# Prompt attention phase: new PSUM bank assignment for turned probabilities and interleaved gate tiles, with the first key turn of the sample phase moved earlier

A Trainium2 kernel in raw Bass, reviewed for correctness before it was run.

## The reference

~~~python
import jax, jax.numpy as jnp
from jax import lax
import numpy as np
D_MODEL = 1024
BATCH = 1
SEQ = 256
DEPTH = 2
DEC_BATCH = 8
DEC_SEQ = 16
PAST_LEN = 512
CHUNK = 64
Q_BLOCK = 128
HEAD_DIM = 64
H_SB = 6
H_FOX = 6
H_DSA = 6
MIX_W = 6 * 64
IDX_HEADS = 4
IDX_DIM = 64
TOPK_MAX = 256
N_BRANCH = 3
D_FF = 2816
ROPE_THETA = 10000.0
EPS = 1e-6
FFN_RES = 0.5
N_MOD = 9
N_NORM = 6
SPLIT_SIZES = (3 * MIX_W, 3 * MIX_W, H_FOX, 3 * MIX_W, IDX_HEADS * IDX_DIM, IDX_DIM, IDX_HEADS, N_BRANCH * D_MODEL)
N_IN = 9 * MIX_W + H_FOX + IDX_HEADS * IDX_DIM + IDX_DIM + IDX_HEADS + N_BRANCH * D_MODEL
kernel_name = 'hybrid_streaming_sb_fox_dsa_step'
def rmsnorm(x, g):
    xf = x.astype(jnp.float32)
    y = xf * lax.rsqrt(jnp.mean(xf * xf, axis=-1, keepdims=True) + EPS)
    return (y * g.astype(jnp.float32)).astype(x.dtype)
def rotary(x, pos):
    half = x.shape[-1] // 2
    inv_freq = ROPE_THETA ** (-jnp.arange(half, dtype=jnp.float32) / half)
    ang = pos.astype(jnp.float32)[:, None] * inv_freq[None, :]
    cos = jnp.cos(ang)[None, :, None, :]
    sin = jnp.sin(ang)[None, :, None, :]
    xf = x.astype(jnp.float32)
    x1, x2 = xf[..., :half], xf[..., half:]
    return jnp.concatenate([x1 * cos - x2 * sin, x1 * sin + x2 * cos], axis=-1).astype(x.dtype)
def block_map(fn, q_args, q_pos):
    tq = q_pos.shape[0]
    qb = min(Q_BLOCK, tq)
    nb = tq // qb
    def split(a):
        return jnp.moveaxis(a.reshape(a.shape[0], nb, qb, *a.shape[2:]), 1, 0)
    xs = tuple(split(a) for a in q_args) + (q_pos.reshape(nb, qb),)
    out = lax.map(lambda args: fn(*args), xs)
    out = jnp.moveaxis(out, 0, 1)
    return out.reshape(out.shape[0], tq, *out.shape[3:])
def stick_breaking_attention(q, k, v, q_pos, k_pos):
    scale = HEAD_DIM ** -0.5
    def block(qb_, qp):
        z = jnp.einsum('bqhd,bkhd->bhqk', qb_, k).astype(jnp.float32) * scale
        mask = k_pos[None, :] < qp[:, None]
        log_keep = jnp.where(mask, jax.nn.log_sigmoid(-z), 0.0)
        suffix = lax.cumsum(log_keep, axis=3, reverse=True) - log_keep
        a = jnp.where(mask, jnp.exp(jax.nn.log_sigmoid(z) + suffix), 0.0)
        return jnp.einsum('bhqk,bkhd->bqhd', a.astype(v.dtype), v)
    return block_map(block, (q,), q_pos)
def forgetting_attention(q, k, v, g_q, g_k, q_pos, k_pos):
    scale = HEAD_DIM ** -0.5
    g_kt = jnp.swapaxes(g_k, 1, 2)
    def block(qb_, gq, qp):
        s = jnp.einsum('bqhd,bkhd->bhqk', qb_, k).astype(jnp.float32) * scale
        s = s + g_kt[:, :, None, :] - jnp.swapaxes(gq, 1, 2)[:, :, :, None]
        mask = k_pos[None, :] <= qp[:, None]
        p = jax.nn.softmax(jnp.where(mask, s, -jnp.inf), axis=-1)
        return jnp.einsum('bhqk,bkhd->bqhd', p.astype(v.dtype), v)
    return block_map(block, (q, g_q), q_pos)
def dsa_attention(q, k, v, q_idx, w_idx, k_idx, q_pos, k_pos):
    scale = HEAD_DIM ** -0.5
    topk = min(TOPK_MAX, k.shape[1] // 4)
    def block(qb_, qib, wib, qp):
        isc = jnp.einsum('bqhd,bkd->bqhk', qib, k_idx).astype(jnp.float32) * (IDX_DIM ** -0.5)
        isc = jnp.einsum('bqhk,bqh->bqk', jax.nn.relu(isc), wib.astype(jnp.float32)) * (IDX_HEADS ** -0.5)
        allowed = (k_pos[None, :] // CHUNK) <= (qp[:, None] // CHUNK)
        isc = jnp.where(allowed[None], isc, -jnp.inf)
        vals, idx = lax.top_k(isc, topk)
        valid = vals > -jnp.inf
        k_sel = jax.vmap(lambda kb, ib: kb[ib])(k, idx)
        v_sel = jax.vmap(lambda vb, ib: vb[ib])(v, idx)
        s = jnp.einsum('bqhd,bqkhd->bhqk', qb_, k_sel).astype(jnp.float32) * scale
        p = jax.nn.softmax(jnp.where(valid[:, None], s, -jnp.inf), axis=-1)
        return jnp.einsum('bhqk,bqkhd->bqhd', p.astype(v.dtype), v_sel)
    return block_map(block, (q, q_idx, w_idx), q_pos)
def swiglu(h, w_up, w_down):
    g, u = jnp.split(h @ w_up, 2, axis=-1)
    return (jax.nn.silu(g) * u) @ w_down
def token_mixing(h, pos, past, w_in, b_forget, w_branch, w_out):
    b, t, _ = h.shape
    offs = np.cumsum(SPLIT_SIZES)[:-1].tolist()
    qkv_sb, qkv_fox, f_logit, qkv_dsa, q_idx, k_idx, w_idx, gate_logit = jnp.split(h @ w_in, offs, axis=-1)
    q_sb, k_sb, v_sb = (a.reshape(b, t, H_SB, HEAD_DIM) for a in jnp.split(qkv_sb, 3, axis=-1))
    q_fox, k_fox, v_fox = (a.reshape(b, t, H_FOX, HEAD_DIM) for a in jnp.split(qkv_fox, 3, axis=-1))
    q_dsa, k_dsa, v_dsa = (a.reshape(b, t, H_DSA, HEAD_DIM) for a in jnp.split(qkv_dsa, 3, axis=-1))
    log_f = jax.nn.log_sigmoid(f_logit + b_forget)
    q_dsa = rotary(q_dsa, pos)
    k_dsa = rotary(k_dsa, pos)
    q_idx = rotary(q_idx.reshape(b, t, IDX_HEADS, IDX_DIM), pos)
    k_idx = rotary(k_idx[:, :, None, :], pos)[:, :, 0, :]
    new = (k_sb, v_sb, k_fox, v_fox, log_f, k_dsa, v_dsa, k_idx)
    if past is None:
        full = new
        k_pos = pos
    else:
        full = tuple(jnp.concatenate([p_, n_], axis=1) for p_, n_ in zip(past, new))
        k_pos = jnp.concatenate([jnp.arange(past[0].shape[1], dtype=jnp.int32), pos])
    ks_sb, vs_sb, ks_fox, vs_fox, lf_all, ks_dsa, vs_dsa, ks_idx = full
    lf = lf_all.astype(jnp.float32)
    g_all = lax.cumsum(lf, axis=1, reverse=True) - lf
    o_sb = stick_breaking_attention(q_sb, ks_sb, vs_sb, pos, k_pos)
    o_fox = forgetting_attention(q_fox, ks_fox, vs_fox, g_all[:, -t:], g_all, pos, k_pos)
    o_dsa = dsa_attention(q_dsa, ks_dsa, vs_dsa, q_idx, w_idx, ks_idx, pos, k_pos)
    y = jnp.stack([o.reshape(b, t, MIX_W) for o in (o_sb, o_fox, o_dsa)], axis=2)
    y = jnp.einsum('btnc,ncd->btnd', y, w_branch)
    gates = jax.nn.sigmoid(gate_logit.reshape(b, t, N_BRANCH, D_MODEL))
    merged = jnp.sum(gates * y, axis=2)
    return merged @ w_out, new
def trunk(x, c, pos, caches, norm_g, w_ada, b_ada, ffn_w_in, ffn_w_out, w_in, b_forget, w_branch, w_out):
    layer_states = []
    for l in range(DEPTH):
        mod = (jax.nn.silu(c) @ w_ada[l] + b_ada[l]).reshape(c.shape[0], N_MOD, D_MODEL)[:, :, None, :]
        h = rmsnorm(x, norm_g[l, 0]) * (1.0 + mod[:, 1]) + mod[:, 0]
        x = x + FFN_RES * mod[:, 2] * rmsnorm(swiglu(h, ffn_w_in[l, 0], ffn_w_out[l, 0]), norm_g[l, 1])
        h = rmsnorm(x, norm_g[l, 2]) * (1.0 + mod[:, 4]) + mod[:, 3]
        past = None if caches is None else tuple(a[l] for a in caches)
        h, st = token_mixing(h, pos, past, w_in[l], b_forget[l], w_branch[l], w_out[l])
        x = x + mod[:, 5] * rmsnorm(h, norm_g[l, 3])
        h = rmsnorm(x, norm_g[l, 4]) * (1.0 + mod[:, 7]) + mod[:, 6]
        x = x + FFN_RES * mod[:, 8] * rmsnorm(swiglu(h, ffn_w_in[l, 1], ffn_w_out[l, 1]), norm_g[l, 5])
        layer_states.append(st)
    states = tuple(jnp.stack(s, axis=0) for s in zip(*layer_states))
    return x, states
def setup_inputs(seed: int = 0) -> dict:
    key = jax.random.key(seed)
    ks = jax.random.split(key, 21)
    def nrm(k, shape):
        return jax.random.normal(k, shape, dtype=jnp.float32)
    kv_sb = (DEPTH, DEC_BATCH, PAST_LEN, H_SB, HEAD_DIM)
    kv_fox = (DEPTH, DEC_BATCH, PAST_LEN, H_FOX, HEAD_DIM)
    kv_dsa = (DEPTH, DEC_BATCH, PAST_LEN, H_DSA, HEAD_DIM)
    return {
        'x_prompt': nrm(ks[0], (BATCH, SEQ, D_MODEL)),
        'x_sample': nrm(ks[1], (DEC_BATCH, DEC_SEQ, D_MODEL)),
        'cache_sb_k': nrm(ks[2], kv_sb),
        'cache_sb_v': nrm(ks[3], kv_sb),
        'cache_fox_k': nrm(ks[4], kv_fox),
        'cache_fox_v': nrm(ks[5], kv_fox),
        'cache_fox_logf': jax.nn.log_sigmoid(1.0 + 0.5 * nrm(ks[6], (DEPTH, DEC_BATCH, PAST_LEN, H_FOX))),
        'cache_dsa_k': nrm(ks[7], kv_dsa),
        'cache_dsa_v': nrm(ks[8], kv_dsa),
        'cache_dsa_kidx': nrm(ks[9], (DEPTH, DEC_BATCH, PAST_LEN, IDX_DIM)),
        'c_prompt': nrm(ks[10], (BATCH, D_MODEL)),
        'c_sample': nrm(ks[11], (DEC_BATCH, D_MODEL)),
        'norm_g': 1.0 + 0.05 * nrm(ks[12], (DEPTH, N_NORM, D_MODEL)),
        'w_ada': nrm(ks[13], (DEPTH, D_MODEL, N_MOD * D_MODEL)) * (0.5 * D_MODEL ** -0.5),
        'b_ada': 0.02 * nrm(ks[14], (DEPTH, N_MOD * D_MODEL)),
        'ffn_w_in': nrm(ks[15], (DEPTH, 2, D_MODEL, 2 * D_FF)) * D_MODEL ** -0.5,
        'ffn_w_out': nrm(ks[16], (DEPTH, 2, D_FF, D_MODEL)) * D_FF ** -0.5,
        'w_in': nrm(ks[17], (DEPTH, D_MODEL, N_IN)) * D_MODEL ** -0.5,
        'b_forget': 1.0 + 0.1 * nrm(ks[18], (DEPTH, H_FOX)),
        'w_branch': nrm(ks[19], (DEPTH, N_BRANCH, MIX_W, D_MODEL)) * MIX_W ** -0.5,
        'w_out': nrm(ks[20], (DEPTH, D_MODEL, D_MODEL)) * D_MODEL ** -0.5,
    }
def reference(x_prompt, x_sample, cache_sb_k, cache_sb_v, cache_fox_k, cache_fox_v, cache_fox_logf,
              cache_dsa_k, cache_dsa_v, cache_dsa_kidx, c_prompt, c_sample,
              norm_g, w_ada, b_ada, ffn_w_in, ffn_w_out, w_in, b_forget, w_branch, w_out):
    pos_p = jnp.arange(x_prompt.shape[1], dtype=jnp.int32)
    pos_s = cache_sb_k.shape[2] + jnp.arange(x_sample.shape[1], dtype=jnp.int32)
    y_prompt, st_p = trunk(x_prompt, c_prompt, pos_p, None,
                           norm_g, w_ada, b_ada, ffn_w_in, ffn_w_out, w_in, b_forget, w_branch, w_out)
    caches = (cache_sb_k, cache_sb_v, cache_fox_k, cache_fox_v, cache_fox_logf,
              cache_dsa_k, cache_dsa_v, cache_dsa_kidx)
    y_sample, st_s = trunk(x_sample, c_sample, pos_s, caches,
                           norm_g, w_ada, b_ada, ffn_w_in, ffn_w_out, w_in, b_forget, w_branch, w_out)
    sb_k_p, sb_v_p, fox_k_p, fox_v_p, fox_logf_p, dsa_k_p, dsa_v_p, dsa_kidx_p = st_p
    sb_k_s, sb_v_s, fox_k_s, fox_v_s, fox_logf_s, dsa_k_s, dsa_v_s, dsa_kidx_s = st_s
    return (y_prompt, y_sample,
            sb_k_p, sb_v_p, fox_k_p, fox_v_p, fox_logf_p, dsa_k_p, dsa_v_p, dsa_kidx_p,
            sb_k_s, sb_v_s, fox_k_s, fox_v_s, fox_logf_s, dsa_k_s, dsa_v_s, dsa_kidx_s)
_drawn_inputs = setup_inputs
def setup_inputs(seed=0):
    import zlib
    import numpy as np
    out = dict(_drawn_inputs(seed))
    spreads = {}
    factors = {}
    for name, (base, spread) in spreads.items():
        noise = np.random.default_rng([zlib.crc32(name.encode()), seed]).standard_normal(out[name].shape)
        drawn = base * np.exp(spread * noise) if base else spread * noise
        out[name] = __import__('jax').numpy.asarray(drawn.astype(out[name].dtype))
    for name, factor in factors.items():
        out[name] = (out[name] * factor).astype(out[name].dtype)
    return out
~~~

## The kernel before

This version passed the check below.

Parts that the change does not touch are left out, as marked.

~~~python
import concourse.bass as bass
from concourse import mybir
from contextlib import ExitStack, contextmanager
ALU = mybir.AluOpType
ACT = mybir.ActivationFunctionType
AXX = mybir.AxisListType.X
F32 = mybir.dt.float32
BF16 = mybir.dt.bfloat16
P = 128
D = 1024
KD = D // P
NPROMPT = 256
NB = 8
NT = 16
NSAMPLE = NB * NT
T = NPROMPT + NSAMPLE
TT = T // P
DEPTH = 2
PAST = 512
KEYS = PAST + NT
PC = PAST // P
NH = 6
HD = 64
NPAIR = NH // 2
MIX = NH * HD
NBR = 3
SB, FOX, DSA = range(NBR)
IH = 4
FF = 2816
NFF = FF // P
NC = 9
NMOD = 9
EPS = 1e-6
SCALE = HD ** -0.5
TOPK_P = NPROMPT // 4
TOPK_S = KEYS // 4
NEG = -1e30
OUT = -2.0 ** 100
TAKEN = -3e38
COL_QKV = [0, 3 * MIX, 6 * MIX + NH]
COL_F = 6 * MIX
COL_IDX = 9 * MIX + NH
NIDX = IH * HD + HD + IH
COL_GATE = COL_IDX + NIDX
GATE_FIRST = [0, 1, 2]
GATE_INDEX = [3, 4, 5]
GATE_SCORE = [6, 7]
GATE_PROMPT = [[8, 9, 10], [11, 12], [13], [14], [15], [16]]
GATE_FIRST_UNIT = 17
GATE_UNIT = {u: (18 + i // 2, i % 2) for i, u in enumerate((0, 1, 3, 4, 6, 7, 9, 10, 12, 13, 15, 16))}
ROUND_P = {0: 2, 2: 3, 3: 3}
ROUND_S = {0: 1, 1: 2, 3: 2, 4: 2, 6: 2, 7: 3, 9: 3, 10: 2}
GATE_HALVES = len(GATE_UNIT) // 2
PROBS_ACT = True
N_IN, N_OUT, N_PROJ, N_GATE, N_BRANCH, N_WOUT = 11, 8, 10, 8, 4, 2
N_ADA, N_ADA_FIRST = 18, 4
PAIRS = NFF
PLAIN, AHEAD = 2, 2
PLAIN_BANK = (4, 1)
SEVENS = PAIRS - PLAIN
KF = NFF // 2
SLAB = [(0, 6), (6, 5)]
SEVEN_OUT = 3
ADA_PAIR = {(0, 0): (4, 7, 10, 13, 16, 19), (0, 1): (5, 9, 13, 17), (1, 0): (4, 7, 10, 13, 16, 19), (1, 1): ()}
ADA_BASE = {(0, 0): N_ADA_FIRST, (0, 1): N_ADA, (1, 0): N_ADA + N_ADA_FIRST, (1, 1): 2 * N_ADA}
ADA_TILE, ADA_UNIT = (4, 8), range(6)
N_ADA_PROJ = len(ADA_TILE) + len(ADA_UNIT)
COEF_NORM, COEF_GAIN = (1, 2, 3, 4, 5, 6), (2, 3, 3, 5, 6, 6)
R_IN = [0, 0]
R_OUT = [R_IN[0] + N_IN - 1, 0]
R_PROJ = R_OUT[0] + N_OUT
R_GATE = R_PROJ + N_PROJ
R_BRANCH = R_GATE + N_GATE - 1
R_WOUT = R_BRANCH + N_BRANCH
R_IN[1] = R_WOUT + N_WOUT
R_OUT[1] = R_IN[1] + N_IN - 1
RINGS = R_OUT[1] + N_OUT
PROJ = [6, 7, 9, 8, 0, 1, 2, 3, 4, 5]
PLAIN_PROJ = 3
SEVEN_PROJ = N_PROJ - PLAIN_PROJ
PROJ_ORDER = [(0, 0), (1, 0), (0, 1), (0, 2), (1, 1), (1, 2), (2, 0), (2, 1), (2, 2)]
PTILES = len(PROJ_ORDER)
HALF = T // 2
GROUP = [slice(0, HALF), slice(HALF, T)]
PROMPT_PART = [slice(0, HALF), slice(HALF, NPROMPT)]
UNIT = 4
NU = NB * NPAIR // UNIT
NSTEP = NU * NBR
NCACHE = NB * NBR
KBUF, VBUF = 3, 4
def unit_groups(s):
    return [(s // NU * NB + g // NPAIR, g % NPAIR) for g in range(s % NU * UNIT, s % NU * UNIT + UNIT)]
def unit_spans(s):
    out, i = [], 0
    while i < UNIT:
        n, a = unit_groups(s)[i]
        k = min(NPAIR - a, UNIT - i)
        out.append((i, i + k, n % NB, a))
        i += k
    return out
def last_part(s):
    before = [u for u in GATE_UNIT if u < s]
    return GATE_UNIT[max(before)] if before else None
def last_unit(n):
    return divmod(NPAIR * n + NPAIR - 1, UNIT)
assert TOPK_P % 8 == 0 and TOPK_S // 8 == 2 * NB
def program(nc, t):
    with ExitStack() as ctx:
        def sb(name, width):
            return ctx.enter_context(nc.sbuf_tensor(name, [P, width], F32))
        def sem(name):
            return ctx.enter_context(nc.semaphore(name))
        X = sb("X", KD * T)[:, :].rearrange("p (k t) -> p k t", k=KD)
        HR = sb("H", KD * T)
        H = HR[:, :].rearrange("p (k t) -> p k t", k=KD)
        BIG = sb("BIG", 24 * T)
        QR = sb("QR", 12960)
        RING = sb("RING", 2 * 4096)
        QKTR = sb("QKT", NBR * 2 * NPAIR * NPROMPT)
        QKT = QKTR[:, :].rearrange("p (r i a t) -> p r i a t", r=NBR, i=2, a=NPAIR)
        QBLKR = sb("QBLK", NBR * NPAIR * NB * 32)
        QBLK = QBLKR[:, :].rearrange(
            "p (r a b c) -> p r a b c", r=NBR, a=NPAIR, b=NB)
        OTR = sb("OT", NBR * NPAIR * T)
        OT = OTR[:, :].rearrange("p (g t) -> p g t", t=T)
        MOD = [sb(f"MOD{l}", NMOD * KD * NC)[:, :].rearrange("p (m c) -> p m c", c=NC) for l in range(DEPTH)]
        BG = [sb(f"BG{l}", 120) for l in range(DEPTH)]
        MASKR = sb("MASKS", 3 * 2 * NPROMPT)
        MASKS = MASKR[:, :].rearrange("p (r q k) -> p r q k", r=3, q=2)
        IDENT = sb("IDENT", P)
        ONES = sb("ONES", 32)
        MEAN = sb("MEAN", P)
        EPSC = sb("EPSC", 1)
        ROPE = sb("ROPE", TT * 2 * 32)[:, :].rearrange("p (t s d) -> p t s d", t=TT, s=2)
        ZERO = sb("ZERO", KEYS)
        OWN = sb("OWN", P + UNIT * NT)
        OWN_HEAD, OWN_ROW = OWN[:, 0:P], OWN[:, P:P + UNIT * NT]
        MSB = sb("MSB", NT)
        ROWS = sb("ROWS", 2 * NT)
        MFOX = sb("MFOX", NT)
        NORM = sb("NORM", 2 * T)
        RSTD, VAR = NORM[:, 0:T], NORM[:, T:2 * T]
        CT = sb("CT", KD * 32)[:, :].rearrange("p (k c) -> p k c", c=32)
        AR = sb("AR", P)
        DMBR = sb("DMB", KEYS)
        DMB = DMBR[:, 0:2 * NPROMPT].rearrange("p (q k) -> p q k", q=2)
        ST = sb("ST", 64)
        LF = sb("LF", 3 * TT * NH)[:, :].rearrange("p (s t h) -> p s t h", s=3, t=TT)
        BF = sb("BF", DEPTH * NH)
        FREG = sb("FREG", TT * 8)[:, :].rearrange("p (t h) -> p t h", t=TT)
        def big(off, n):
            return BIG[:, off:off + n]
        def qr(off, n):
            return QR[:, off:off + n]
        HID = big(0, NFF * T).rearrange("p (j t) -> p j t", t=T)
        G = big(0, 24 * T).rearrange("p (j t) -> p j t", t=T)
        Y = qr(0, KD * T).rearrange("p (k t) -> p k t", t=T)
        SQ = OTR[:, 0:KD * T].rearrange("p (k t) -> p k t", t=T)
        MG = qr(6144, KD * T).rearrange("p (k t) -> p k t", t=T)
        MGT = qr(9216, T)
        FE = [qr(7680, T), qr(12288, T)]
        FT = qr(6144 + 2 * T, 2 * T).rearrange("p (j t) -> p j t", t=T)
        GU = qr(0, 4 * T).rearrange("p (s c) -> p s c", s=2)
# ... lines 164 to 166 left out
        SW = qr(3072, 6 * 512).rearrange("p (s v k c) -> p s v k c", s=2, v=3, k=KD // 2)
        SO = [[qr(3072 + 1536 * i, 768), qr(3840 + 1536 * i, 768), qr(6144 + 768 * i, 768)] for i in range(2)]
        TO = [QKTR[:, 0:KF * HALF], QBLKR[:, 0:KF * HALF], QKTR[:, KF * HALF:2 * KF * HALF], HR[:, 0:KF * HALF]]
        TO = [x.rearrange("p (k t) -> p k t", t=HALF) for x in TO]
        P1O, U2O, U43O = HR[:, 2112:2304], HR[:, 2304:2496], HR[:, 2496:2880]
        TH = OTR[:, 0:4 * 768].rearrange("p (v k t) -> p v k t", v=4, k=KD // 2)
        ADA = qr(8192, KD * 512).rearrange("p (k w) -> p k w", w=512)
        ADAP = big(5120, KD * 512).rearrange("p (k w) -> p k w", w=512)
        ADA_FIRST = [RING[:, 0:4096], RING[:, 4096:8192], qr(8192, 4096), big(4096, 4096)]
        ADA_FIRST = [a.rearrange("p (k w) -> p k w", w=512) for a in ADA_FIRST]
        BGR = [big(8192 + i * P, P) for i in range(DEPTH)]
        XIN = QKTR[:, 0:KD * 512].rearrange("p (k w) -> p k w", w=512)
        XGATE = QKTR[:, 0:KD * MIX].rearrange("p (k w) -> p k w", w=MIX)
        YOUT = qr(6144, 3072)
        QK = qr(0, NBR * TT * 2 * MIX).rearrange("p (r t c) -> p r t c", r=NBR, t=TT)
        VT = qr(6912, NBR * TT * MIX).rearrange("p (r t c) -> p r t c", r=NBR, t=TT)
        QX = 10368
        GS, GX, LFC = qr(QX, KEYS), qr(QX + KEYS, KEYS), qr(QX + 2 * KEYS, PC * 48)
        RT = QKTR[:, 3072:4608]
        P1P, U2P, U43P = qr(QX + 1248, HALF), qr(QX + 1248 + HALF, HALF), qr(QX + 1248 + T, T)
        TP = [x.rearrange("p (v k c) -> p v k c", v=4, k=KD // 2) for x in (big(1152, 3072), QKTR[:, 0:3072])]
        SH = [RING[:, 4096 * (v // 2) + 3072 + 512 * (v % 2):4096 * (v // 2) + 3584 + 512 * (v % 2)] for v in range(3)]
        SH = [x.rearrange("p (k c) -> p k c", c=P) for x in SH + [RING[:, 7680:8192]]]
        QI2 = qr(QX + 2080, IH * P).rearrange("p (h c) -> p h c", h=IH)
        RL, ISC = qr(QX, 1024), qr(QX + 1024, NPROMPT)
        WK = [RSTD[:, 0:NPROMPT], VAR[:, 0:NPROMPT]]
        KNT = [RING[:, 3072:4096], RING[:, 7168:8192]]
        KNT = [KNT[r // 2][:, (r % 2) * MIX:(r % 2 + 1) * MIX].rearrange("p (g t) -> p g t", t=NT) for r in range(NBR)]
        WKS = RING[:, 7168 + MIX:7168 + MIX + KEYS]
        M8 = ST[:, 56:64]
        IDX = OTR[:, 0:TT * NIDX].rearrange("p (t c) -> p t c", t=TT)
        o = TT * NIDX
        KI2 = OTR[:, o:o + TT * P].rearrange("p (t c) -> p t c", t=TT); o += TT * P
        KIC = OTR[:, o:o + PC * NB * HD].rearrange("p (c w) -> p c w", c=PC); o += PC * NB * HD
        assert o <= NBR * NPAIR * T
        o = 0
        KIT = qr(o, 4 * KEYS).rearrange("p (b k) -> p b k", b=4); o += 4 * KEYS
        QIP = qr(o, IH * P).rearrange("p (h i c) -> p h i c", h=IH, i=4); o += IH * P
        QIT = qr(o, 2 * NPROMPT).rearrange("p (a t) -> p a t", a=2); o += 2 * NPROMPT
        KITP = qr(o, NPROMPT); o += NPROMPT
        assert o <= 6912
        EP, LP = (qr(i * 1536, 1536).rearrange("p (h k) -> p h k", h=NH) for i in (1, 2))
        ZP = [[qr(o, 768).rearrange("p (h k) -> p h k", h=NPAIR) for o in zs] for zs in ((0, 768), (6144, QX + 1536))]
        PTP = qr(3 * 1536, 1536).rearrange("p (h k q) -> p h k q", h=NH, k=2)
        GB = qr(QX, 1536).rearrange("p (h k) -> p h k", h=NH)
        KC = QKTR[:, 0:KBUF * PC * MIX].rearrange("p (s c w) -> p s c w", s=KBUF, c=PC)
        KT = [qr(i * 4608, UNIT * KEYS).rearrange("p (i k) -> p i k", i=UNIT) for i in range(2)]
        VC = [qr(o, PC * MIX).rearrange("p (c w) -> p c w", c=PC) for o in (3072, 10368, 6720, 8256)]
        VN = [qr(2112, MIX), qr(2496, MIX), qr(9792, MIX), MASKR[:, 2 * KEYS:2 * KEYS + MIX]]
        ES = [qr(11904 + i * KEYS, KEYS) for i in range(2)]
        ZS = DMBR[:, :]
        BX = [MASKR[:, i * KEYS:(i + 1) * KEYS] for i in range(2)]
        LS = BX[1]
        HALVES = BX[0].bitcast(BF16)
        PICK = HALVES[:, 0:NB * 2 * NT].rearrange("p (b c) -> p b c", b=NB)
        OUTS = HALVES[:, NB * 2 * NT:NB * 2 * NT + KEYS]
        OU = [NORM[:, (PC + 1) * P:(PC + 2) * P], AR[:, :]]
        PTS = NORM[:, 0:(PC + 1) * P].rearrange("p (c q) -> p c q", q=P)
# ... lines 225 to 230 left out
        PS = ctx.enter_context(nc.psum_tensor("PS", [P, 8, 512], F32))
        g_s = nc.dram_tensor("scr_g_sample", (NB * NH * NT, KEYS), F32, kind="Internal").ap()
        g_p = nc.dram_tensor("scr_g_prompt", (NH, NPROMPT), F32, kind="Internal").ap()
# ... lines 234 to 309 left out
        def _(sp):
# ... lines 311 to 314 left out
            sp.dma_start(BIG[1:NC, 0:D], t["c_sample"]).then_inc(in_c, 16)
            sp.dma_start(IDENT[:, :], t["k_ident"]).then_inc(in_id, 16)
            for l in range(DEPTH):
                sp.dma_start(BGR[l][0:72, :], t["b_ada"][l].rearrange("(m p) -> m p", p=P)).then_inc(bg_full, 16)
# ... lines 319 to 415 left out
            for l in range(DEPTH):
# ... lines 417 to 477 left out
                def load_keys(n):
                    r, b = divmod(n, NB)
                    ck = t[("cache_sb_k", "cache_fox_k", "cache_dsa_k")[r]]
                    if n >= KBUF:
                        u, i = last_unit(n - KBUF)
                        sp.wait_ge(kt_ready, 2 * (l * NSTEP + u) + 1 + i // 3)
                        settle(sp)
                    sp.dma_start(KC[:, n % KBUF, :, :],
                                 ck[l, b].rearrange("(c p) h d -> p c (h d)", p=P)).then_inc(k_full[n % KBUF], 16)
                for n in range(KBUF):
                    load_keys(n)
# ... lines 489 to 514 left out
        def _(pe):
# ... lines 516 to 538 left out
            def mean(q, g):
                pe.wait_ge(sums_copied[g], q + 1)
                pe.matmul(PS[:, 6 + g, 0:HALF], MEAN[:, :], VAR[:, GROUP[g]], start=True, stop=True).then_inc(ms_ready[g], 1)
            def ada_unit(w, bank=6, col=0):
                for k in range(KD):
                    for j in range(4):
                        mm = pe.matmul(PS[32 * j:32 * j + 32, bank, col:col + P], CT[:, k, :], w[:, k, j * P:(j + 1) * P],
                                       start=(k == 0), stop=(k == KD - 1))
                mm.then_inc(acc_ready, 1)
            def ada_turned(a, bank=7):
                pe.wait_ge(ar_ready, a + 1)
                pe.wait_ge(mod_free, a + 1)
                pe.transpose(PS[:, bank, 0:P], AR[:, :], IDENT[:, :]).then_inc(mod_ready, 1)
            def ada_in_turn(a):
                pe.wait_ge(ada_full, 32 * (a - N_ADA_FIRST + 1))
                ada_unit(ADA)
            def swiglu_in(l, f):
# ... lines 556 to 564 left out
                lo, hi = slice(0, 4), slice(4, KD)
                def product(bank, g, a, x):
                    for k in range(4):
                        mm = pe.matmul(PS[:, bank, GROUP[g]], a[:, k, :], x[:, k, :], start=(k == 0), stop=(k == 3))
# ... lines 569 to 608 left out
                for p in range(PLAIN, PAIRS):
# ... lines 610 to 619 left out
                    if not ahead:
                        product(bank, 0, gate[:, lo], H[:, lo, GROUP[0]])
                        product(bank, 1, gate[:, hi], H[:, hi, GROUP[0]]).then_inc(p1_ready, 1)
                    pe.wait_ge(th_ready, 2 * l + f + 1)
                    pe.wait_ge(sw_ready, n + 1)
# ... lines 625 to 629 left out
                    product(bank + 1, 0, sw[:, 0], TH[:, 0])
                    product(bank + 1, 1, up[:, lo], TH[:, 2]).then_inc(prod_ready, 1)
                    product(bank + 2, 0, sw[:, 2], H[:, hi, GROUP[1]])
                    product(bank + 2, 1, up[:, hi], TH[:, 3]).then_inc(gu_ready, 1)
                    if pending is not None:
                        ada_turned(pending)
# ... lines 636 to 643 left out
            def swiglu_out(l, f):
# ... lines 645 to 648 left out
                for mp in range(SEVEN_OUT):
                    n = fn * SEVEN_OUT + mp
                    for half in range(2):
# ... lines 652 to 659 left out
                        first = half == 0
                        def product(bank, a, x):
                            for k in range(kn):
                                mm = pe.matmul(PS[:, bank, 0:HALF], a[:, k, :], x[:, k, :],
# ... lines 664 to 745 left out
            for l in range(DEPTH):
# ... lines 747 to 800 left out
                pe.wait_ge(p_free, l * PTILES + PTILES + 3)
                pe.wait_ge(gate_taken, l * 24 + 3)
                for u in range(SEVEN_PROJ):
                    g = l * SEVEN_PROJ + u
                    full(l, R_PROJ + PLAIN_PROJ + u)
                    w = ring(l, R_PROJ + PLAIN_PROJ + u, KD, MIX)
                    tp = TP[u % 2]
                    def product(bank, half, a, x):
                        for k in range(4):
                            mm = pe.matmul(PS[:, bank, GROUP[half]], a[:, k, :], x[:, k, :], start=(k == 0), stop=(k == 3))
# ... lines 811 to 849 left out
                pe.wait_ge(mod_free, a + 1)
                def gate_tile(n, bank, taken):
                    r = R_GATE + n // 3 - 1
                    if n % 3 == 0:
                        full(l, r)
                    if taken:
                        pe.wait_ge(gate_taken, l * 24 + taken)
                    w = ring(l, r, KD, MIX)
                    for k in range(KD):
# ... lines 859 to 864 left out
                for r in range(NBR):
                    for tt in range(TT):
# ... lines 867 to 873 left out
                        for a in range(NPAIR):
                            mm = pe.transpose(PS[:, 4 + 2 * (n % 2), a * P:(a + 1) * P], QK[:, r, tt, MIX + a * P:MIX + (a + 1) * P], IDENT[:, :])
                        mm.then_inc(k_turned, 1)
                        n += 1
                gate_tile(GATE_INDEX[0], 0, 0)
                pe.wait_ge(q_taken, (l + 1) * NBR * TT)
                pe.wait_ge(k_taken, (l + 1) * NBR * TT)
                pe.wait_ge(dup_ready, l + 1)
                for tt in range(2):
                    pe.wait_ge(it_free, l * 8 + (tt + 1))
                    for a in range(2):
                        pe.transpose(PS[:, 5 + tt, a * P:(a + 1) * P], IDX[:, tt, a * P:(a + 1) * P], IDENT[:, :])
                    pe.transpose(PS[:, 5 + tt, 2 * P:3 * P], KI2[:, tt, :], IDENT[:, :]).then_inc(it_ready, 1)
                gate_tile(GATE_INDEX[1], 1, 0)
                pe.wait_ge(it_free, l * 8 + 3)
                for h in range(IH):
                    mm = pe.transpose(PS[:, 5, h * P:(h + 1) * P], QI2[:, h, :], IDENT[:, :])
                mm.then_inc(it_ready, 1)
                pe.wait_ge(it_free, l * 8 + 4)
                pe.transpose(PS[:, 6, 0:P], KI2[:, 2, :], IDENT[:, :]).then_inc(it_ready, 1)
                gate_tile(GATE_INDEX[2], 2, 0)
                pe.wait_ge(ki_full, l * 64 + 64)
                for bp in range(4):
                    pe.wait_ge(it_free, l * 8 + (5 + bp))
                    for c in range(PC):
                        mm = pe.transpose(PS[:, 5 + bp % 2, c * P:(c + 1) * P], KIC[:, c, bp * P:(bp + 1) * P], IDENT[:, :])
                    mm.then_inc(it_ready, 1)
                pe.wait_ge(gate_taken, l * 24 + GATE_INDEX[-1] + 1)
                pe.wait_ge(it_free, l * 8 + 4)
                for qt in range(2):
# ... lines 904 to 908 left out
                def prompt_scores(it):
                    r, qt = it // 2, it % 2
                    if it:
                        pe.wait_ge(z_taken, l * 6 + it)
                    for h in range(NH):
                        s = slice(64 * (h % 2), 64 * (h % 2) + 64)
# ... lines 915 to 919 left out
                for h in range(IH):
                    if h >= 2:
                        pe.wait_ge(relu_ready, l * 6 + 1)
                        gate_tile(GATE_SCORE[h - 2], h - 2, 0)
                        pe.wait_ge(relu_ready, l * 6 + (h + 1))
                    for half in range(2):
                        for bp in range(4):
                            mm = pe.matmul(PS[32 * bp:32 * bp + 32, 4 + 2 * (h % 2) + half, 0:264], QIP[:, h, bp, :],
                                           KIT[:, bp, half * 264:(half + 1) * 264], start=True, stop=True)
                    mm.then_inc(is_ready, 1)
                pe.wait_ge(gate_taken, l * 24 + GATE_SCORE[-1] + 1)
                prompt_scores(0)
                pe.wait_ge(relu_ready, l * 6 + 5)
                gate_tile(GATE_PROMPT[0][0], 4, 0)
                prompt_scores(1)
                pe.wait_ge(relu_ready, l * 6 + 6)
                for i, n in enumerate(GATE_PROMPT[0][1:]):
                    gate_tile(n, 4 + i, (n, 0)[i])
                pe.wait_ge(gate_taken, l * 24 + GATE_PROMPT[0][-1] + 1)
                for it in range(6):
                    r = it // 2
                    pe.wait_ge(p_done, l * 6 + (it + 1))
                    for g in range(3):
                        n = 3 * it + g
                        if n >= 2:
                            pe.wait_ge(pt_copied, l * 18 + (n - 1))
                        for j in range(4):
                            mm = pe.transpose(PS[:, 5 + n % 2, j * P:(j + 1) * P],
                                              EP[:, 2 * g + j // 2, (j % 2) * P:(j % 2 + 1) * P], IDENT[:, :])
                        mm.then_inc(pt_ready, 1)
                    if it + 2 < 6:
                        prompt_scores(it + 2)
                    if it:
                        pe.wait_ge(po_copied, l * 6 + it)
                    pe.wait_ge(pt_copied, l * 18 + (3 * it + 3))
                    for h in range(NH):
                        for kt in range(2):
                            mm = pe.matmul(PS[64 * (h % 2):64 * (h % 2) + 64, 7, (h // 2) * P:(h // 2 + 1) * P],
                                           VT[:, r, kt, h * HD:(h + 1) * HD],
                                           PTP[:, (h % 2) * NPAIR + h // 2, kt, :],
                                           start=(kt == 0), stop=(kt == 1))
                    mm.then_inc(pv_out, 1)
                    if it == 4:
                        pe.wait_ge(gate_taken, l * 24 + GATE_PROMPT[4][0] + 1)
                    if it + 1 < 6:
                        for i, n in enumerate(GATE_PROMPT[it + 1]):
                            gate_tile(n, 4 + i, GATE_PROMPT[it][-1] + 1)
                        if len(GATE_PROMPT[it + 1]) > 1:
                            pe.wait_ge(gate_taken, l * 24 + GATE_PROMPT[it + 1][-1] + 1)
                pe.wait_ge(po_copied, l * 6 + 6)
                def turn_group(s, i, bank):
                    n, a = unit_groups(s)[i]
                    pe.wait_ge(k_full[n % KBUF], l * (NCACHE // KBUF * 16) + 16 * (n // KBUF + 1))
                    for c in range(PC):
                        mm = pe.transpose(PS[:, bank, c * P:(c + 1) * P], KC[:, n % KBUF, c, a * P:(a + 1) * P], IDENT[:, :])
                    return mm
                def part_copied(s):
                    if last_part(s):
                        n, half = last_part(s)
                        if half:
                            pe.wait_ge(gate_taken, l * 24 + n + 1)
                        else:
                            pe.wait_ge(half_taken, l * GATE_HALVES + n - GATE_FIRST_UNIT)
                def turn_fourth(s):
                    part_copied(s - 1)
                    if s >= 3:
                        pe.wait_ge(sn_copied, l * NSTEP + s - 2)
                    turn_group(s, 3, 3).then_inc(kt_ready, 1)
                def turn_three(s):
                    pe.wait_ge(kt_free, 3 * (l * NSTEP + s) + 1)
                    for i in range(3):
                        mm = turn_group(s, i, i)
                    mm.then_inc(kt_ready, 1)
                def gate_part(s):
                    n, half = GATE_UNIT[s]
                    r = R_GATE + n // 3 - 1
                    if half == 0 and n % 3 == 0:
                        full(l, r)
                    part_copied(s)
                    pe.wait_ge(kt_free, 3 * (l * NSTEP + min(s + 2, NSTEP)) + 1)
                    w = ring(l, r, KD, MIX)
                    for k in range(KD):
# ... lines 1002 to 1004 left out
                def scores(s):
                    pe.wait_ge(kt_free, 3 * (l * NSTEP + s) + 4)
                    if l or s:
                        pe.wait_ge(sz_taken, l * NSTEP + s)
# ... lines 1009 to 1012 left out
                    for half in range(2):
                        for i, (n, a) in enumerate(unit_groups(s)):
                            mm = pe.matmul(PS[32 * i:32 * i + 32, 4 + half, 0:264], QBLK[:, n // NB, a, n % NB, :],
                                           KT[s % 2][:, i, half * 264:(half + 1) * 264], start=True,
# ... lines 1017 to 1020 left out
                        if masked:
                            for i, (n, a) in enumerate(unit_groups(s)):
                                mm = pe.matmul(PS[32 * i:32 * i + 32, 4 + half, 0:264], PICK[:, n % NB, :],
                                               OUTS[:, half * 264:(half + 1) * 264], start=False, stop=True)
                    mm.then_inc(ss_ready, 1)
                def values(s):
                    for n in sorted({n for n, _ in unit_groups(s)}):
                        pe.wait_ge(v_full[n % VBUF], l * (NCACHE // VBUF * 32) + 32 * (n // VBUF + 1))
                    pe.wait_ge(ou_ready, l * NSTEP + s + 1)
                    if l or s:
                        pe.wait_ge(o_free, l * NSTEP + s)
                    pe.wait_ge(st_copied, l * NSTEP + s + 1)
                    pe.wait_ge(sn_copied, l * NSTEP + s + 1)
                    for c in range(PC + 1):
                        k = P if c < PC else NT
                        for i, (n, a) in enumerate(unit_groups(s)):
                            v = VC[n % VBUF][:, c, a * P:(a + 1) * P] if c < PC else VN[n % VBUF][0:NT, a * P:(a + 1) * P]
                            mm = pe.matmul(PS[32 * i:32 * i + 32, 7, 0:P], PTS[0:k, c, i * 32:(i + 1) * 32], v,
                                           start=(c == 0), stop=(c == PC))
                    mm.then_inc(pv_ready, 1)
                def output(s):
# ... lines 1042 to 1044 left out
                def turn_probs(s):
# ... lines 1046 to 1049 left out
                    if s:
                        pe.wait_ge(st_copied, l * NSTEP + s)
                    for c in range(PC):
                        mm = pe.transpose(PS[:, 6, c * P:(c + 1) * P], ES[s % 2][:, c * P:(c + 1) * P], IDENT[:, :])
                    mm.then_inc(st_ready, 1)
                def turn_new_probs(s):
                    pe.wait_ge(kt_free, 3 * (l * NSTEP + min(s + 3, NSTEP)) + 1)
                    if last_part(s + 1):
                        part_copied(s + 1)
                    if s:
                        pe.wait_ge(sn_copied, l * NSTEP + s)
                    pe.transpose(PS[0:NT, 3, 3 * P:4 * P], ES[s % 2][:, PAST:KEYS], IDENT[:, :]).then_inc(st_ready, 1)
                def step(s):
                    if s < NSTEP:
# ... lines 1064 to 1070 left out
                        turn_new_probs(s - 1)
                    if s in GATE_UNIT:
                        gate_part(s)
                    if s + 2 < NSTEP:
                        turn_three(s + 2)
                        turn_fourth(s + 2)
                turn_three(0)
                turn_fourth(0)
                gate_tile(GATE_FIRST_UNIT, 4, GATE_FIRST_UNIT)
                turn_three(1)
                turn_fourth(1)
                pe.wait_ge(gate_taken, l * 24 + GATE_FIRST_UNIT + 1)
                def branch(i, m, n):
                    if m == 0 and n == 0:
# ... lines 1085 to 1153 left out
        def _(act):
            begin, link = chained(act, ach)
            A = nc.scalar.activation
# ... lines 1157 to 1252 left out
            for l in range(DEPTH):
# ... lines 1254 to 1267 left out
                def conditioned(a):
# ... lines 1269 to 1275 left out
                    ins.then_inc(mod_free, 1)
                def take_gate(n, bank):
                    act.wait_ge(gate_ready, l * 24 + (n + 1))
                    A(G[:, n, :], PS[:, bank, 0:T], ACT.Copy).then_inc(gate_taken, 1)
                def store(name, r, src):
                    cols = slice(0, MIX) if src is VT else slice(MIX, 2 * MIX)
# ... lines 1282 to 1363 left out
                for tt in range(2):
# ... lines 1365 to 1367 left out
                    A(KITP[:, tt * P:(tt + 1) * P], PS[:, 5 + tt, 2 * P:3 * P], ACT.Copy).then_inc(it_free, 1)
                take_gate(GATE_INDEX[1], 1)
                act.wait_ge(it_ready, l * 8 + 3)
                begin()
# ... lines 1372 to 1384 left out
                A(KIT[64:128, :, PAST:KEYS], src[64:128, :, 1, :], ACT.Copy).then_inc(it_free, 1)
                take_gate(GATE_INDEX[2], 2)
                for bp in range(4):
                    act.wait_ge(it_ready, l * 8 + (5 + bp))
# ... lines 1389 to 1391 left out
                for n in range(6):
# ... lines 1393 to 1397 left out
                    else:
                        A(RL[:, 0:KEYS].rearrange("p (s k) -> p s k", s=2), PS[:, 4 + 2 * (n % 2):6 + 2 * (n % 2), 0:264],
                          ACT.Relu, scale=1 / 16).then_inc(relu_ready, 1)
                        if n in (2, 4):
                            take_gate(GATE_SCORE[n // 2 - 1], n // 2 - 1)
                def exponentials(it):
                    r = it // 2
# ... lines 1405 to 1419 left out
                            if h < NH - 1:
                                link(ins)
                    ins.then_inc(e_ready, 1)
                take_gate(GATE_PROMPT[0][0], 4)
                exponentials(0)
                for i, n in enumerate(GATE_PROMPT[0][1:]):
                    take_gate(n, 4 + i)
                for it in range(6):
                    r = it // 2
                    for g in range(3):
                        act.wait_ge(pt_ready, l * 18 + (3 * it + g + 1))
                        A(PTP[:, 2 * g:2 * g + 2, :, :], PS[:, 5 + (3 * it + g) % 2, :].rearrange("p (h k q) -> p h k q", h=2, k=2),
                          ACT.Copy).then_inc(pt_copied, 1)
                    if it + 1 < 6:
                        exponentials(it + 1)
                    act.wait_ge(pv_out, l * 6 + (it + 1))
                    A(OT[:, 3 * r:3 * r + 3, (it % 2) * P:(it % 2 + 1) * P],
                      PS[:, 7, 0:MIX].rearrange("p (a q) -> p a q", a=NPAIR), ACT.Copy).then_inc(po_copied, 1)
                    if it + 1 < 6:
                        for i, n in enumerate(GATE_PROMPT[it + 1]):
                            take_gate(n, (4, 5)[i])
                def turned_fourth(s):
                    act.wait_ge(kt_ready, 2 * (l * NSTEP + s) + 2)
                    A(KT[s % 2][:, 3, 0:PAST], PS[:, 3, :], ACT.Copy).then_inc(kt_free, 1)
                def turned_three(s):
                    g = s % NU * UNIT
                    act.wait_ge(kt_ready, 2 * (l * NSTEP + s) + 1)
                    A(KT[s % 2][:, 0:3, 0:PAST], PS[:, 0:3, :], ACT.Copy).then_inc(kt_free, 1)
                    A(KT[s % 2][:, :, PAST:KEYS], KNT[s // NU][:, g:g + UNIT, :], ACT.Copy).then_inc(kt_free, 1)
                def take_part(s):
                    n, half = GATE_UNIT[s]
                    if half:
                        act.wait_ge(gate_ready, l * 24 + n + 1)
                    else:
                        act.wait_ge(half_ready, l * GATE_HALVES + n - GATE_FIRST_UNIT)
                    A(G[:, n, GROUP[half]], PS[:, 3, 0:HALF], ACT.Copy).then_inc(gate_taken if half else half_taken, 1)
                def step(s):
                    e = ES[s % 2]
# ... lines 1458 to 1472 left out
                    if PROBS_ACT and 1 <= s <= NU:
                        act.wait_ge(st_ready, 2 * (l * NSTEP + s - 1) + 1)
                        if s >= 2:
                            act.wait_ge(pv_ready, l * NSTEP + s + 1)
                        A(PTS[:, 0:PC, :], PS[:, 6, :].rearrange("p (c q) -> p c q", q=P), ACT.Copy).then_inc(st_copied, 1)
                    if s in GATE_UNIT:
                        take_part(s)
                    if 1 <= s <= NSTEP:
                        act.wait_ge(st_ready, 2 * (l * NSTEP + s - 1) + 2)
                        if s >= 2:
                            act.wait_ge(pv_ready, l * NSTEP + s + 1)
                        A(PTS[0:NT, PC, :], PS[0:NT, 3, 3 * P:4 * P], ACT.Copy).then_inc(sn_copied, 1)
                    if s + 2 < NSTEP:
                        turned_three(s + 2)
# ... lines 1487 to 1489 left out
                turned_fourth(0)
                take_gate(GATE_FIRST_UNIT, 4)
                turned_three(1)
                turned_fourth(1)
                for s in range(NSTEP + 2):
                    step(s)
                act.wait_ge(gate_taken, l * 24 + 24)
                for m in range(KD):
                    g = G[:, m::KD, :]
# ... lines 1499 to 1539 left out
        def _(pool):
            for l in range(DEPTH):
# ... lines 1542 to 1557 left out
                load_values(0)
                pool.wait_ge(z_taken, l * 6 + 4)
                load_values(1)
                pool.wait_ge(po_copied, l * 6 + 6)
# ... lines 1562 to 1577 left out
        def _(dve):
            begin, link = chained(dve, vch)
            V = nc.vector
# ... lines 1581 to 1630 left out
            def post_norm(b, g):
# ... lines 1632 to 1645 left out
                dve.wait_ge(x_ready[g], 8 * b + 16)
            def ada_rows(a, bank=6):
                dve.wait_ge(acc_ready, a + 1)
                V.tensor_copy(AR[:, :], PS[:, bank, 0:P]).then_inc(ar_ready, 1)
            def ada_columns(a, bank=7):
                l, m = divmod(a, N_ADA)
                dve.wait_ge(mod_ready, a + 1)
# ... lines 1653 to 1866 left out
            for l in range(DEPTH):
# ... lines 1868 to 1995 left out
                def biased(it):
                    r, qt = it // 2, it % 2
                    Z = ZP[it % 2]
# ... lines 1999 to 2003 left out
                    for z in range(2):
                        S = PS[:, 2 * z:2 * z + 2, :].rearrange("p b (h k) -> p (b h) k", h=2)[:, 0:NPAIR, :]
# ... lines 2006 to 2021 left out
                def probs(it):
                    Z = ZP[it % 2]
# ... lines 2024 to 2060 left out
                def turned_probs(s):
                    if not (PROBS_ACT and s < NU):
                        dve.wait_ge(st_ready, 2 * (l * NSTEP + s) + 1)
                        V.tensor_copy(PTS[:, 0:PC, :], PS[:, 6, :].rearrange("p (c q) -> p c q", q=P)).then_inc(st_copied, 1)
                def output_rows(s):
                    p = s % 4
# ... lines 2067 to 2137 left out
_INS = ["x_prompt", "x_sample", "cache_sb_k", "cache_sb_v", "cache_fox_k", "cache_fox_v", "cache_fox_logf",
        "cache_dsa_k", "cache_dsa_v", "cache_dsa_kidx", "c_prompt", "c_sample", "norm_g", "w_ada", "b_ada",
        "ffn_w_in", "ffn_w_out", "w_in", "b_forget", "w_branch", "w_out"]
_P, _S = (DEPTH, 1, NPROMPT), (DEPTH, NB, NT)
_STATE = [("sb_k", (NH, HD)), ("sb_v", (NH, HD)), ("fox_k", (NH, HD)), ("fox_v", (NH, HD)), ("fox_logf", (NH,)),
          ("dsa_k", (NH, HD)), ("dsa_v", (NH, HD)), ("dsa_kidx", (HD,))]
_OUTS = ([("o_y_p", (1, NPROMPT, D)), ("o_y_s", (NB, NT, D))]
         + [(f"o_{n}_p", _P + s) for n, s in _STATE] + [(f"o_{n}_s", _S + s) for n, s in _STATE])
def shape_constants():
# ... lines 2147 to 2150 left out
    pos = np.concatenate([np.arange(NPROMPT), np.tile(PAST + np.arange(NT), NB)]).astype(np.float32)
# ... lines 2152 to 2154 left out
    tq = np.tile(np.arange(NT), 2 * UNIT)[:, None]
# ... lines 2156 to 2165 left out
def kernel(**inputs):
# ... lines 2167 to 2173 left out
    t = {n: nc.dram_tensor(n, a.shape, _mybir.dt.from_np(a.dtype), kind="ExternalInput").ap() for n, a in arrays.items()}
    t.update({n: nc.dram_tensor(n, s, F32, kind="ExternalOutput").ap() for n, s in _OUTS})
# ... lines 2176 to 2179 left out
~~~

## The change

The change gives each of the three turned-probability groups of a prompt round its own PSUM bank (5, 6 and 4), so that the TensorE no longer waits on a two-bank rotation of copies. Gate tiles are placed in banks that their round leaves free, and the waits on their evacuation move next to the transposes that need the bank. The last prompt gate tile goes to score bank 0 once the final scores have been consumed. The first three key turns of the sample phase are issued inside the last prompt round, so that they overlap its tail.

~~~diff
--- before.py
+++ after.py
@@ -46,8 +46,9 @@
 GATE_INDEX = [3, 4, 5]
 GATE_SCORE = [6, 7]
 GATE_PROMPT = [[8, 9, 10], [11, 12], [13], [14], [15], [16]]
 GATE_FIRST_UNIT = 17
+PT_BANK = (5, 6, 4)
 GATE_UNIT = {u: (18 + i // 2, i % 2) for i, u in enumerate((0, 1, 3, 4, 6, 7, 9, 10, 12, 13, 15, 16))}
 ROUND_P = {0: 2, 2: 3, 3: 3}
 ROUND_S = {0: 1, 1: 2, 3: 2, 4: 2, 6: 2, 7: 3, 9: 3, 10: 2}
 GATE_HALVES = len(GATE_UNIT) // 2
@@ -97,8 +98,12 @@
         k = min(NPAIR - a, UNIT - i)
         out.append((i, i + k, n % NB, a))
         i += k
     return out
+def prompt_bank(it, i):
+    if it == 5:
+        return 0
+    return 4 if i + 1 == len(GATE_PROMPT[it]) else 5
 def last_part(s):
     before = [u for u in GATE_UNIT if u < s]
     return GATE_UNIT[max(before)] if before else None
 def last_unit(n):
@@ -926,30 +931,47 @@
                         for bp in range(4):
                             mm = pe.matmul(PS[32 * bp:32 * bp + 32, 4 + 2 * (h % 2) + half, 0:264], QIP[:, h, bp, :],
                                            KIT[:, bp, half * 264:(half + 1) * 264], start=True, stop=True)
                     mm.then_inc(is_ready, 1)
+                def turn_group(s, i, bank):
+                    n, a = unit_groups(s)[i]
+                    pe.wait_ge(k_full[n % KBUF], l * (NCACHE // KBUF * 16) + 16 * (n // KBUF + 1))
+                    for c in range(PC):
+                        mm = pe.transpose(PS[:, bank, c * P:(c + 1) * P], KC[:, n % KBUF, c, a * P:(a + 1) * P], IDENT[:, :])
+                    return mm
+                def turn_three(s):
+                    pe.wait_ge(kt_free, 3 * (l * NSTEP + s) + 1)
+                    for i in range(3):
+                        mm = turn_group(s, i, i)
+                    mm.then_inc(kt_ready, 1)
                 pe.wait_ge(gate_taken, l * 24 + GATE_SCORE[-1] + 1)
                 prompt_scores(0)
                 pe.wait_ge(relu_ready, l * 6 + 5)
                 gate_tile(GATE_PROMPT[0][0], 4, 0)
                 prompt_scores(1)
                 pe.wait_ge(relu_ready, l * 6 + 6)
                 for i, n in enumerate(GATE_PROMPT[0][1:]):
-                    gate_tile(n, 4 + i, (n, 0)[i])
-                pe.wait_ge(gate_taken, l * 24 + GATE_PROMPT[0][-1] + 1)
+                    gate_tile(n, 5 - i, (0, n - 1)[i])
                 for it in range(6):
                     r = it // 2
                     pe.wait_ge(p_done, l * 6 + (it + 1))
                     for g in range(3):
-                        n = 3 * it + g
-                        if n >= 2:
-                            pe.wait_ge(pt_copied, l * 18 + (n - 1))
+                        if g == 0 and it < 2:
+                            pe.wait_ge(gate_taken, l * 24 + GATE_PROMPT[it][-1])
+                        if g == 2 and it < 5:
+                            pe.wait_ge(gate_taken, l * 24 + GATE_PROMPT[it][-1] + 1)
                         for j in range(4):
-                            mm = pe.transpose(PS[:, 5 + n % 2, j * P:(j + 1) * P],
+                            mm = pe.transpose(PS[:, PT_BANK[g], j * P:(j + 1) * P],
                                               EP[:, 2 * g + j // 2, (j % 2) * P:(j % 2 + 1) * P], IDENT[:, :])
                         mm.then_inc(pt_ready, 1)
                     if it + 2 < 6:
                         prompt_scores(it + 2)
+                    if it == 4:
+                        pe.wait_ge(z_taken, l * 6 + 6 + 1)
+                        gate_tile(GATE_PROMPT[5][0], prompt_bank(5, 0), 0)
+                    if it == 5:
+                        pe.wait_ge(gate_taken, l * 24 + GATE_PROMPT[5][0] + 1)
+                        turn_three(0)
                     if it:
                         pe.wait_ge(po_copied, l * 6 + it)
                     pe.wait_ge(pt_copied, l * 18 + (3 * it + 3))
                     for h in range(NH):
@@ -958,22 +980,12 @@
                                            VT[:, r, kt, h * HD:(h + 1) * HD],
                                            PTP[:, (h % 2) * NPAIR + h // 2, kt, :],
                                            start=(kt == 0), stop=(kt == 1))
                     mm.then_inc(pv_out, 1)
-                    if it == 4:
-                        pe.wait_ge(gate_taken, l * 24 + GATE_PROMPT[4][0] + 1)
-                    if it + 1 < 6:
+                    if it + 1 < 5:
                         for i, n in enumerate(GATE_PROMPT[it + 1]):
-                            gate_tile(n, 4 + i, GATE_PROMPT[it][-1] + 1)
-                        if len(GATE_PROMPT[it + 1]) > 1:
-                            pe.wait_ge(gate_taken, l * 24 + GATE_PROMPT[it + 1][-1] + 1)
+                            gate_tile(n, prompt_bank(it + 1, i), 0)
                 pe.wait_ge(po_copied, l * 6 + 6)
-                def turn_group(s, i, bank):
-                    n, a = unit_groups(s)[i]
-                    pe.wait_ge(k_full[n % KBUF], l * (NCACHE // KBUF * 16) + 16 * (n // KBUF + 1))
-                    for c in range(PC):
-                        mm = pe.transpose(PS[:, bank, c * P:(c + 1) * P], KC[:, n % KBUF, c, a * P:(a + 1) * P], IDENT[:, :])
-                    return mm
                 def part_copied(s):
                     if last_part(s):
                         n, half = last_part(s)
                         if half:
@@ -984,13 +996,8 @@
                     part_copied(s - 1)
                     if s >= 3:
                         pe.wait_ge(sn_copied, l * NSTEP + s - 2)
                     turn_group(s, 3, 3).then_inc(kt_ready, 1)
-                def turn_three(s):
-                    pe.wait_ge(kt_free, 3 * (l * NSTEP + s) + 1)
-                    for i in range(3):
-                        mm = turn_group(s, i, i)
-                    mm.then_inc(kt_ready, 1)
                 def gate_part(s):
                     n, half = GATE_UNIT[s]
                     r = R_GATE + n // 3 - 1
                     if half == 0 and n % 3 == 0:
@@ -1073,9 +1080,8 @@
                         gate_part(s)
                     if s + 2 < NSTEP:
                         turn_three(s + 2)
                         turn_fourth(s + 2)
-                turn_three(0)
                 turn_fourth(0)
                 gate_tile(GATE_FIRST_UNIT, 4, GATE_FIRST_UNIT)
                 turn_three(1)
                 turn_fourth(1)
@@ -1422,23 +1428,23 @@
                     ins.then_inc(e_ready, 1)
                 take_gate(GATE_PROMPT[0][0], 4)
                 exponentials(0)
                 for i, n in enumerate(GATE_PROMPT[0][1:]):
-                    take_gate(n, 4 + i)
+                    take_gate(n, 5 - i)
                 for it in range(6):
                     r = it // 2
                     for g in range(3):
                         act.wait_ge(pt_ready, l * 18 + (3 * it + g + 1))
-                        A(PTP[:, 2 * g:2 * g + 2, :, :], PS[:, 5 + (3 * it + g) % 2, :].rearrange("p (h k q) -> p h k q", h=2, k=2),
+                        A(PTP[:, 2 * g:2 * g + 2, :, :], PS[:, PT_BANK[g], :].rearrange("p (h k q) -> p h k q", h=2, k=2),
                           ACT.Copy).then_inc(pt_copied, 1)
                     if it + 1 < 6:
                         exponentials(it + 1)
                     act.wait_ge(pv_out, l * 6 + (it + 1))
                     A(OT[:, 3 * r:3 * r + 3, (it % 2) * P:(it % 2 + 1) * P],
                       PS[:, 7, 0:MIX].rearrange("p (a q) -> p a q", a=NPAIR), ACT.Copy).then_inc(po_copied, 1)
                     if it + 1 < 6:
                         for i, n in enumerate(GATE_PROMPT[it + 1]):
-                            take_gate(n, (4, 5)[i])
+                            take_gate(n, prompt_bank(it + 1, i))
                 def turned_fourth(s):
                     act.wait_ge(kt_ready, 2 * (l * NSTEP + s) + 2)
                     A(KT[s % 2][:, 3, 0:PAST], PS[:, 3, :], ACT.Copy).then_inc(kt_free, 1)
                 def turned_three(s):
~~~

## The check

The check is the build for the chip, then a run in the instruction-level simulator with its race detector on. The run must end, and the outputs must be finite and agree with the reference within bounds. The ways it can end:

A. it passes
B. a data race: two accesses to the same memory (SBUF, PSUM or DRAM) that nothing orders, a PSUM bank conflict among them
C. a semaphore race: a wait that different increments can meet, or an increment or clear that is not ordered with a wait and can change what the wait sees
D. deadlock or hang: instructions wait on each other for ever, whether the build finds the cycle, the simulator stops, or the run times out
E. NaN or inf turns up in an output or on the way
F. wrong values: finite, but they differ from the reference by more than the check allows
G. a read of memory that was never written or still holds another tile's data, or an access out of bounds
H. the build refuses the kernel: no space, an operand or instruction that the hardware rules do not allow, or a check of the builder such as low-precision accumulation
I. the chip stops the program with an error

## The review, before the run

The main risks are PSUM reuse between PE, ACT and DVE, and the counts of the waits that were moved or added.

**Banks 4 and 5 before the loop.** Gate 8 goes to bank 4 after `relu_ready` reaches 5. Gate 9 goes to bank 5 after it reaches 6. Gate 10 returns to bank 4 with `taken` = 9, so gate 8 has left. ACT reads 8 from bank 4, 9 from `5 - 0` and 10 from `5 - 1`. Both sides agree.

**Turned probabilities, banks 5, 6, 4.**
- In rounds 0 and 1, g=0 waits for `gate_taken` 10 and 12. Gates 9 and 11 have then left bank 5.
- In rounds 0 to 4, g=2 waits for 11, 13, 14, 15 and 16. The last gate of the round has then left bank 4.
- Dropping the rotating `pt_copied` wait is safe. Each round's PV waits for `pt_copied` at `3 * it + 3`, so all three banks are copied before the next round or the next gate tile in one of them.
- Bank 6 is released by relu 6 and then by those same copies.

**Gate order.** Gates 11 and 12 go to banks 5 and 4, gates 13 to 15 to bank 4, and gate 16 to bank 0. `prompt_bank` is used on both engines, and gate numbers are produced and taken in the same order. Bank 7 is still ordered by `po_copied`.

**Gate 16 in bank 0.** This is the place of least trust. Bank 0 holds part of the scores of round 5, so PE must wait until DVE has consumed them. The new line is `pe.wait_ge(z_taken, l * 6 + 6 + 1)`.

The value of `z_taken` follows from its other uses, although its increment is in lines not shown:
- `prompt_scores(it)` waits for `l * 6 + it`, which is one increment per round of `biased` and six per layer.
- The pool waits for `l * 6 + 4` before `load_values(1)`. That load overwrites `VC[1]` at 10368, the same place as `GB`. Four increments must therefore mean that rounds 0 to 3 are finished.
- A seventh increment in layer 0 would let `prompt_scores(1)` of layer 1, which waits for 7, overwrite scores still being read. The previous version passed with the race detector on, and the DVE code is unchanged.

So after `biased(5)` of layer 0 the semaphore stands at 6, and PE asks for 7. The seventh increment comes from `biased(0)` of layer 1. That needs `prompt_scores(0)` of layer 1, which PE issues only after this wait.

PE stops in round 4 before its PV matmuls. ACT then waits for `pv_out` at `l * 6 + 5`, and the DVE and the queues that depend on them stop in turn. The correct threshold would be `l * 6 + 6`. Layer 1 would have the same fault, with 13 wanted and 12 available.

**`turn_three(0)` in round 5.** It writes banks 0 to 2. Gate 16 is waited for with `gate_taken` 17. Banks 1 and 2 would be free after a correct `z_taken` wait of 6. Its `kt_ready` increment still precedes that of `turn_fourth(0)`. Its waits on `kt_free` and `k_full` depend partly on lines not shown. A cycle there is possible, but it would come after the stop found above.

**Closures.** `turn_group` and `turn_three` are now defined before their first use. Their bodies are unchanged.

**Gate 17 in bank 4.** It follows `pt_copied` 18 and `gate_taken` 17, so it is safe.

**Numerics, shapes, dtypes.** Every changed operand keeps its shape, and each output stays within one bank. No arithmetic changes. No new read of unwritten memory appears before round 4.

Nothing that runs before the wait in round 4 looks unordered, so the stop should be the first failure.

Chances: A 3%, B 3%, C 1%, D 91%, E 0.5%, F 0.5%, G 0.5%, H 0.4%, I 0.1%.

Forecast: D.

## The result

The version deadlocked.

~~~text
DeadlockException: Deadlock detected!
simulate(): machine quiescent with 43 timeline(s) still parked — deadlock:
  core 0 I-13143: parked on SemWait { wait: SyncWait { sync_type: semaphore, id: 215, ant_name: Some("ppo_ready"), wait_mode: sem_ge_imm, wait_value: Some(5), wait_reg: None }, receive_overhead_ns: 8 }
  core 0 I-13145: parked on DeviceAcquire { device: Engine { engine: Activation, component: WAIT_STAGE }, role: OTHER, parts: DeviceParts { mask: 65535, mode: 0 } }
  core 0 I-13147: parked on DeviceAcquire { device: Engine { engine: Activation, component: WAIT_STAGE }, role: OTHER, parts: DeviceParts { mask: 65535, mode: 0 } }
  core 0 I-13149: parked on DeviceAcquire { device: Engine { engine: Activation, component: WAIT_STAGE }, role: OTHER, parts: DeviceParts { mask: 65535, mode: 0 } }
  core 0 I-13151: parked on DeviceAcquire { device: Engine { engine: Activation, component: WAIT_STAGE }, role: OTHER, parts: DeviceParts { mask: 65535, mode: 0 } }
  core 0 I-13153: parked on DeviceAcquire { device: Engine { engine: Activation, component: WAIT_STAGE }, role: OTHER, parts: DeviceParts { mask: 65535, mode: 0 } }
  core 0 I-13155: parked on DeviceAcquire { device: Engine { engine: Activation, component: WAIT_STAGE }, role: OTHER, parts: DeviceParts { mask: 65535, mode: 0 } }
  core 0 I-15251: parked on SemWait { wait: SyncWait { sync_type: semaphore, id: 216, ant_name: Some("ppo_copied"), wait_mode: sem_ge_imm, wait_value: Some(6), wait_reg: None }, receive_overhead_ns: 8 }
  core 0 I-17001: parked on SemWait { wait: SyncWait { sync_type: semaphore, id: 216, ant_name: Some("ppo_copied"), wait_mode: sem_ge_imm, wait_value: Some(6), wait_reg: None }, receive_overhead_ns: 11 }
  core 0 I-257: parked on SemWait { wait: SyncWait { sync_type: semaphore, id: 228, ant_name: Some("kt_ready"), wait_mode: sem_ge_imm, wait_value: Some(1), wait_reg: None }, receive_overhead_ns: 0 }
  core 0 I-3541: parked on DeviceAcquire { device: Engine { engine: PE, component: WAIT_STAGE }, role: OTHER, parts: DeviceParts { mask: 65535, mode: 0 } }
  core 0 I-3541: parked on SemWait { wait: SyncWait { sync_type: semaphore, id: 209, ant_name: Some("pz_taken"), wait_mode: sem_ge_imm, wait_value: Some(7), wait_reg: None }, receive_overhead_ns: 29 }
  core 0 I-3542: parked on DeviceAcquire { device: Engine { engine: PE, component: WAIT_STAGE }, role: OTHER, parts: DeviceParts { mask: 65535, mode: 0 } }
  core 0 I-3543: parked on DeviceAcquire { device: Engine { engine: PE, component: WAIT_STAGE }, role: OTHER, parts: DeviceParts { mask: 65535, mode: 0 } }
[cut]
~~~

## The repair

A later version passed the same check. Against the failing version:

~~~diff
--- before.py
+++ after.py
@@ -960,19 +960,19 @@
                         if g == 2 and it < 5:
                             pe.wait_ge(gate_taken, l * 24 + GATE_PROMPT[it][-1] + 1)
                         for j in range(4):
                             mm = pe.transpose(PS[:, PT_BANK[g], j * P:(j + 1) * P],
                                               EP[:, 2 * g + j // 2, (j % 2) * P:(j % 2 + 1) * P], IDENT[:, :])
                         mm.then_inc(pt_ready, 1)
                     if it + 2 < 6:
                         prompt_scores(it + 2)
                     if it == 4:
-                        pe.wait_ge(z_taken, l * 6 + 6 + 1)
+                        pe.wait_ge(z_taken, l * 6 + 6)
                         gate_tile(GATE_PROMPT[5][0], prompt_bank(5, 0), 0)
                     if it == 5:
                         pe.wait_ge(gate_taken, l * 24 + GATE_PROMPT[5][0] + 1)
                         turn_three(0)
                     if it:
                         pe.wait_ge(po_copied, l * 6 + it)
                     pe.wait_ge(pt_copied, l * 18 + (3 * it + 3))
                     for h in range(NH):
                         for kt in range(2):
~~~

## Why

The cause is one added line in the PE loop, in round `it == 4`:

`pe.wait_ge(z_taken, l * 6 + 6 + 1)`

In layer 0 it asks for 7. The printed waits show what `z_taken` counts. `prompt_scores(it)` waits for `l * 6 + it`, so one increment is owed for each consumed round, six in a layer. The increments themselves are in lines left out above.

**Waiter and holder in code order.** In layer 0 PE issues `prompt_scores(5)` in round 3, through `if it + 2 < 6`. Round 4 issues no more scores, and then comes the new wait. After it in PE's stream come the gate 16 tile, the PV matmuls of round 4, round 5, the sample phase, and only then `prompt_scores(0)` of layer 1. The seventh increment belongs to the consumption of those layer 1 scores. PE therefore waits for something that its own later instructions must first make possible.

**How the message follows.** The tool names the semaphores by their own strings. `pz_taken`, `ppo_ready` and `ppo_copied` match `z_taken`, `pv_out` and `po_copied` by their values, since the declarations are left out.
- I-3541 is parked on `pz_taken` at 7, with PE's wait stage full behind it. The other printed wait that gives 7 is `prompt_scores(1)` of layer 1. PE cannot be there, because Activation is parked on `ppo_ready` at 5.
- That 5 is `act.wait_ge(pv_out, l * 6 + (it + 1))` with `l` = 0 and `it` = 4. The PV of round 4 stands after the bad wait in PE's stream, so it was never issued.
- The two waits on `ppo_copied` at 6 need the output copy of round 5, which Activation never reaches. The pool's `pool.wait_ge(po_copied, l * 6 + 6)` has this value.
- `kt_ready` at 1 is what `load_keys(3)` asks: `last_unit(0)` is (0, 2), so the value is 2·0 + 1 + 0. `turn_three(0)` would give it, in round 5.

**The repair.** It changes the one line to `l * 6 + 6`. Six increments mean that all six rounds of scores are consumed, so gate 16 may write bank 0, and `turn_three(0)` may later write banks 0 to 2. The wait is still there and still orders the writes of PE after the reads of DVE. The repaired version passed with the race detector on, so this cures the fault and does not merely silence the check.

The two runs also fix the count. The repaired run got past 6 at this place, and the failing run never reached 7, so the semaphore stood at 6.

The `PT_BANK` rotation, `prompt_bank`, the moved `gate_taken` waits and the early `turn_three(0)` are unchanged by the repair and passed with it. They play no part in the deadlock.

The tool does not print the value of `pz_taken`, and the cut part of its list is unknown. Layer 1 would ask for 13 where 12 are due; that is not run.

## On a chip

It would hang on a chip too, since PE runs its matmuls in program order and the seventh increment needs scores that stand later in PE's own stream. The Trainium skill's page "Debugging Trainium Hangs" names an unsatisfiable set of semaphore waits as a cause of kernel hangs, and the run would end in an execution timeout. No chip run is shown.

## The review in hindsight

The review was right, in both letter and line. The deciding step was to treat `z_taken` as a count with a known total per layer: "one increment per round of `biased` and six per layer". The increment was not visible, so it drew that total from the wait in `prompt_scores`. It then supported it with the pool's `l * 6 + 4` and with the fact that the earlier version passed.

It then placed the seventh increment after the wait in PE's own order: "PE issues only after this wait". It also predicted the first dependent stop, `pv_out` at `l * 6 + 5`, and the tool shows Activation parked on `ppo_ready` at 5. It gave the repaired threshold, `l * 6 + 6`.

It left open whether the `kt_free` and `k_full` waits of `turn_three(0)` could form a second cycle, because they depend partly on lines not shown. The passing repair keeps that call in place, so there is none.

## What to carry to other kernels

When a change adds a wait on an existing semaphore, work out how many increments can have been supplied by that point, earlier loop trips included, and compare the threshold with that total. Where the increment is out of sight, the older waits on the same semaphore point to the convention: here `l * 6 + it` already counted finished rounds, so all six rounds of layer 0 is 6 and not 7. If the missing increment depends on work that stands later in the waiter's own in-order stream, the wait can never end.
